# A change to a kernel

A Trainium2 kernel in Tile. Each change is traced through the code before it is run; then its result is given, and at the end why.

## The inputs

From the reference program:

~~~python
D_MODEL = 1024
BATCH = 1
SEQ = 512
DEPTH = 2
GRID_W = 64
CTX_LEN = 256
N_BRANCH = 4
BRANCH_W = D_MODEL // 2
HEAD_DIM = 64
A_HEADS = BRANCH_W // HEAD_DIM
A_KV = 2
W_HEADS = BRANCH_W // HEAD_DIM
W_KV = 2
WINDOW = 128
Q_BLOCK = 128
B_GROUPS = 4
B_GROUP_W = BRANCH_W // B_GROUPS
CHUNK = 128
M_HEADS = 4
M_HD = BRANCH_W // M_HEADS
M_CHUNK = 128
CONV_W = 3
ROPE_THETA = 10000.0
EPS = 1e-6
IN_LAYOUT = (
    ('a_q', A_HEADS * HEAD_DIM), ('a_k', A_KV * HEAD_DIM), ('a_v', A_KV * HEAD_DIM), ('a_gate', BRANCH_W),
    ('w_q', W_HEADS * HEAD_DIM), ('w_k', W_KV * HEAD_DIM), ('w_v', W_KV * HEAD_DIM), ('w_gate', BRANCH_W),
    ('g_u', BRANCH_W), ('g_v', BRANCH_W), ('g_gate', BRANCH_W),
    ('m_qkv', 3 * BRANCH_W), ('m_i', 2 * M_HEADS), ('m_f', 2 * M_HEADS), ('m_o', BRANCH_W), ('m_gate', BRANCH_W),
    ('merge', N_BRANCH * D_MODEL),
)
D_IN = sum(size for _, size in IN_LAYOUT)
kernel_name = 'hybrid_prefix_dit_block'
def setup_inputs(seed: int = 0) -> dict:
    key = jax.random.key(seed)
    ks = jax.random.split(key, 24)
    f32 = jnp.float32
    def nrm(k, shape, s):
        return jax.random.normal(k, shape, f32) * s
    return {
        'x': nrm(ks[0], (BATCH, SEQ, D_MODEL), 1.0),
        'c': nrm(ks[1], (BATCH, D_MODEL), 1.0),
        'ctx': nrm(ks[2], (BATCH, CTX_LEN, D_MODEL), 1.0),
        'c_ctx': nrm(ks[3], (D_MODEL,), 1.0),
        'w_mod': nrm(ks[4], (DEPTH, D_MODEL, 3 * D_MODEL), 0.2 * D_MODEL ** -0.5),
        'b_mod': nrm(ks[5], (DEPTH, 3 * D_MODEL), 0.02),
        'g_pre': 1.0 + nrm(ks[6], (DEPTH, D_MODEL), 0.02),
        'g_post': 1.0 + nrm(ks[7], (DEPTH, D_MODEL), 0.02),
        'w_in': nrm(ks[8], (DEPTH, D_MODEL, D_IN), D_MODEL ** -0.5),
        'a_q_norm': 1.0 + nrm(ks[9], (DEPTH, HEAD_DIM), 0.02),
        'a_k_norm': 1.0 + nrm(ks[10], (DEPTH, HEAD_DIM), 0.02),
        'w_sink': nrm(ks[11], (DEPTH, W_HEADS), 0.5),
        'sg_ln_g': 1.0 + nrm(ks[12], (DEPTH, BRANCH_W), 0.02),
        'sg_ln_b': nrm(ks[13], (DEPTH, BRANCH_W), 0.02),
        'sg_w': nrm(ks[14], (DEPTH, B_GROUPS, CHUNK, CHUNK), CHUNK ** -0.5),
        'sg_b': 1.0 + nrm(ks[15], (DEPTH, B_GROUPS, CHUNK), 0.1),
        'm_conv': nrm(ks[16], (DEPTH, CONV_W, 3 * BRANCH_W), CONV_W ** -0.5),
        'm_b_i': nrm(ks[17], (DEPTH, 2, M_HEADS), 0.1),
        'm_b_f': jnp.linspace(3.0, 6.0, M_HEADS, dtype=f32) + nrm(ks[18], (DEPTH, 2, M_HEADS), 0.1),
        'm_norm': 1.0 + nrm(ks[19], (DEPTH, BRANCH_W), 0.02),
        'w_branch': nrm(ks[20], (DEPTH, N_BRANCH, BRANCH_W, D_MODEL), BRANCH_W ** -0.5),
        'w_out': nrm(ks[21], (DEPTH, D_MODEL, D_MODEL), D_MODEL ** -0.5),
    }
def setup_inputs(seed=0):
    import zlib
    import numpy as np
    out = dict(_drawn_inputs(seed))
    spreads = {}
    factors = {'ctx': 4.364,
     'c_ctx': 4.592,
     'g_pre': 8.0,
     'g_post': 8.0,
     'a_q_norm': 8.0,
     'a_k_norm': 8.0,
     'w_sink': 8.0,
     'sg_ln_g': 8.0,
     'sg_ln_b': 8.0,
     'sg_b': 5.68,
     'm_b_i': 8.0,
     'm_norm': 8.0}
    for name, (base, spread) in spreads.items():
        noise = np.random.default_rng([zlib.crc32(name.encode()), seed]).standard_normal(out[name].shape)
        drawn = base * np.exp(spread * noise) if base else spread * noise
        out[name] = jnp.asarray(drawn.astype(out[name].dtype))
    for name, factor in factors.items():
        out[name] = (out[name] * factor).astype(out[name].dtype)
    return out
~~~

## The kernel

This version passes the check below. Parts that the changes do not touch are left out, as marked.

~~~python
from contextlib import ExitStack
import numpy as np
import concourse.bass as bass
import concourse.tile as tile
from concourse import mybir
from concourse._compat import with_exitstack
F32 = mybir.dt.float32
F32R = mybir.dt.float32r
AF = mybir.ActivationFunctionType
ALU = mybir.AluOpType
AX = mybir.AxisListType
PSUM = bass.MemoryType.PSUM
DRAM = bass.MemoryType.DRAM
D = 1024
KT = 8
XT = 4
NT = 6
NTOK = 768
SEQ = 512
EPS = 1e-6
NEG = -1.0e30
UW = 2176
# ... lines 23 to 45 left out
IN_UNITS = _in_units()
UNIT_POS = {n: i for i, n in enumerate([n for n in IN_UNITS if n != "a_kv"])}
MERGE0 = 6672
OFF = 250
RATIO = ((1.5, 1.3, 1.5), (1.2, 0.4, 1.5))
N2, N3 = 1, 1
LEAD = (2,4)
LAG = 26.0
SIDE_UNITS = ([(0, i) for i in range(8, 12)] + [(1, i) for i in range(8)], [(1, i) for i in range(8, 12)])
SIDE_FROM = (30, 10)
SIDE_RATE = (0.8, 0.6)
SIDE_K = 1
AFTER = {(0, 6): "g_v0", (0, 7): "g_v1", (2, 0): "g_u0", (2, 3): "g_u1"}
FILL_ORDER = (
# ... lines 60 to 63 left out
SPOTS = [{} if "g_v0" in f.split() else AFTER for f in FILL_ORDER]
GROUPS = (((4, 5, 0, 1), (2, 3)), ((0, 1), (2, 3)))
EARLY = [(l, int(n[1]), int(n[3])) for l in range(2) for n in FILL_ORDER[l].split() if n[0] == "t"]
WHOLE = [(l, b, j) for l in range(2) for b in range(4) for j in range(KT) if (l, b, j // 2) not in EARLY]
@with_exitstack
def tile_hybrid_block(ctx, tc, A, out):
    nc = tc.nc
    sy, act, dve, pool, pe = nc.sync, nc.scalar, nc.vector, nc.gpsimd, nc.tensor
    const = ctx.enter_context(tc.tile_pool(name="const", bufs=1))
    xtp = ctx.enter_context(tc.tile_pool(name="xt", bufs=1))
    wp = ctx.enter_context(tc.tile_pool(name="w", bufs=2))
    bigp = ctx.enter_context(tc.tile_pool(name="big", bufs=4))
    mp = ctx.enter_context(tc.tile_pool(name="m", bufs=8))
    vp = ctx.enter_context(tc.tile_pool(name="v", bufs=2))
    tp = ctx.enter_context(tc.tile_pool(name="t", bufs=2))
    yp = ctx.enter_context(tc.tile_pool(name="y", bufs=8))
    ps_s = ctx.enter_context(tc.tile_pool(name="ps_s", bufs=2, space=PSUM))
    ps_b = ctx.enter_context(tc.tile_pool(name="ps_b", bufs=1, space=PSUM))
    ps_d = ctx.enter_context(tc.tile_pool(name="ps_d", bufs=3, space=PSUM))
    dp = ctx.enter_context(tc.tile_pool(name="dram", bufs=1, space=DRAM))
    def S():
        return ps_s.tile([128, 1024], F32, tag="s", name="s")
    def B():
        return ps_b.tile([128, 512], F32, tag="b", name="b")
    def DB():
        return ps_d.tile([128, 512], F32, tag="d", name="d")
    def BIG(shape, dt=F32):
        return bigp.tile(shape, dt, tag="big", name="big")
    def M(n=768, dt=F32):
        return mp.tile([128, n], dt, tag="m", name="m")
    def V6(shape, dt=F32):
        return vp.tile(shape, dt, tag="v", name="v")
    def T1():
        return tp.tile([128, 256], F32, tag="t1", name="t1", bufs=7)
    def ST():
        return tp.tile([128, 512], F32, tag="st", name="st", bufs=3)
    def XS(p=128, n=256):
        return tp.tile([p, n], F32, tag="xs", name="xs", bufs=4)
    def YD(n):
        return yp.tile([128, n], F32, tag="yd", name="yd")
    def YX(n):
        return yp.tile([128, n], F32, tag="yx", name="yx", bufs=12)
    def G48(n=48):
        return yp.tile([128, n], F32, tag="g", name="g", bufs=3)
    def v3(ap, k):
        return ap.rearrange("p (k n) -> p k n", k=k)
    def bc(ap, shape):
        return ap.to_broadcast(shape)
    def rd(ap):
        return ap.bitcast(F32)
    def ctile(name, shape):
        return const.tile(shape, F32, tag=name, name=name)
    cT = const.tile([128, KT, 2], F32, tag="cT", name="cT")
    act.dma_start(out=cT, in_=A["c_both"])
    cth = const.tile([128, KT, 2], F32, tag="cth", name="cth")
# ... lines 119 to 121 left out
    dve.tensor_scalar(cH, cT, 0.5, None, op0=ALU.mult)
    id_raw = ST()[:, :128]
    act.dma_start(out=id_raw, in_=A["c_ident"])
    ident_r = const.tile([128, 128], F32R, tag="ident", name="ident")
# ... lines 126 to 131 left out
    for i in range(2):
        dve.reduce_sum(out=sel[:, i:i + 1], in_=ident[:, i:128:32], axis=AX.X)
    mask, tri = ctile("mask", [128, 2, 128]), ctile("tri", [128, 2, 128])
    cosT, sinT = ctile("cosT", [128, XT, 64]), ctile("sinT", [128, XT, 64])
    ones = const.tile([128, 128], F32, tag="ones", name="ones")
    dve.memset(ones, 1.0)
    mhalf = const.tile([128, 8], F32, tag="mhalf", name="mhalf")
    dve.memset(mhalf, -0.5)
    FIRST = ["a_kv", "a_q0"]
    FILL = [f.split() for f in FILL_ORDER]
    BRANCHES = (0, 1, 3, 2)
    stream = []
    for l in range(2):
        stream += [("in", l, n) for n in FIRST + FILL[l][:1]] + [None] * (len(FILL[l]) - 1)
        for bi, b in enumerate(BRANCHES):
            for j in range(KT):
                if (l, b, j // 2) not in EARLY:
                    stream.append(("br", l, b, j))
                elif j % 2 == 0:
                    stream.append(("bp", l, b, j // 2))
                if (bi, j) in SPOTS[l]:
                    stream.append(("in", l, SPOTS[l][bi, j]))
        stream += [("out", l, i) for _ in GROUPS[l] for i in range(4)]
    def src_of(d):
        if d[0] == "in":
            if d[2] == "a_kv":
                return A["w_akv"][d[1]], 2176
            if d[2][0] == "t":
                return A["w_mg"][EARLY.index((d[1], int(d[2][1]), int(d[2][3])))], 2048
            return A["w_in"][d[1], UNIT_POS[d[2]]], 2048
        if d[0] == "br":
            return A["w_br"][WHOLE.index(d[1:])], 1536
        if d[0] == "bp":
            return A["w_bp"][EARLY.index(d[1:])], 1024
        return A["w_out"][d[1], d[2]], 2048
    ready = {}
    state = {"next": 0}
    def start_load(i):
        src, n = src_of(stream[i])
        hn = n // 2
        def half(j):
            raw = wp.tile([128, UW // 2], F32, tag="wr", name="wr", bufs=3)
            sy.dma_start(out=raw[:, :hn], in_=src[:, j * hn:(j + 1) * hn])
            return raw[:, :hn]
        raws = [half(j) for j in range(2)] if i < 2 else [None, None]
        def split(halves=(0, 1)):
            if 0 in halves:
                ready[i] = tuple(wp.tile([128, UW], F32R, tag=t, name=t) for t in ("wh", "wl"))
            wh, wl = ready[i]
            for j in halves:
                raw = raws[j] if i < 2 else half(j)
                sl = slice(j * hn, (j + 1) * hn)
                act.copy(wh[:, sl], raw)
                dve.tensor_sub(wl[:, sl], raw, rd(wh[:, sl]))
        return split
    def emit_load(i):
        start_load(i)()
    def take(d, ahead=1):
        i = state["next"]
        assert stream[i] == d, (stream[i], d)
        state["next"] = i + 1
        for j in range(i, i + 1 + ahead):
            if j < len(stream) and j not in ready and stream[j] is not None:
                emit_load(j)
        return ready[i]
    def mm(o, l, r, start, stop):
        pe.matmul(o, l, r, start=start, stop=stop)
    modc, sums = {}, {}
    gates = [dp.tile([2, D], F32, name=f"gates{l}") for l in range(2)]
    gate_g, gate_c = {}, {}
    def side(units):
        def load(l, i, half):
            raw = wp.tile([128, UW // 2], F32, tag="wr", name="wr", bufs=3)[:, :1024]
            sy.dma_start(out=raw, in_=A["w_mod"][l, i][:, half * 1024:half * 1024 + 1024])
            return v3(raw, 4)
        sums = None
        for l, i in units:
            ns = 2 if l == 0 or i < 8 else 1
            for half in range(2):
                raw = load(l, i, half)
                yield
                if half == 0:
                    if sums is not None:
                        side_sums(*sums)
                    acc = [T1() for _ in range(ns)]
                    sums = (l, i, acc)
                for k in range(4):
                    kk = 4 * half + k
                    for s in range(ns):
                        if kk == 0:
                            dve.tensor_scalar(acc[s], raw[:, k, :], cH[:, kk, s:s + 1], None, op0=ALU.mult)
                        else:
                            dve.scalar_tensor_tensor(out=acc[s], in0=raw[:, k, :], scalar=cH[:, kk, s:s + 1],
                                                     in1=acc[s], op0=ALU.mult, op1=ALU.add)
                    if k % SIDE_K == SIDE_K - 1 and k < 3:
                        yield
        yield
        side_sums(*sums)
    def side_sums(l, i, acc):
        ns = len(acc)
        pc = DB()
        for s in range(ns):
            for h in range(2):
                mm(pc[:, 2 * s + h:2 * s + h + 1], acc[s][:, h * 128:h * 128 + 128], ones[:, 0:1], True, True)
        if (l, i) in ((1, 0), (0, 8), (1, 8)):
            n = 16 if i == 0 else 8
            raw = const.tile([128, 2, n], F32, tag=f"sums{n}", name="sums", bufs=1)
            bcol = const.tile([128, n], F32, tag=f"bcol{n}", name="bcol", bufs=1)
            gcol = const.tile([128, 8], F32, tag="gcol", name="gcol", bufs=2)
            sy.dma_start(out=bcol, in_=A["b_col"][l][:, 0:16] if n == 16 else A["b_col"][l][:, 16:24])
            sy.dma_start(out=gcol, in_=A["g_pre"][l] if n == 16 else A["g_pcol"][l])
            sums[l, i // 8] = (raw, bcol, gcol)
        raw, bcol, gcol = sums[l, i // 8]
        c = 2 * i if i < 8 else 2 * i - 16
        act.copy(raw[:, :ns, c:c + 2], pc[:, :2 * ns].rearrange("p (s h) -> p s h", s=ns))
        if i == 7:
            dve.tensor_add(raw, raw, bc(bcol.rearrange("p (o n) -> p o n", o=1), [128, 2, 16]))
            mc = modc[l] = const.tile([128, KT, 4], F32, tag="modc", name="modc", bufs=2)
            rv = raw.rearrange("p s (j h) -> p j s h", h=2)
            dve.tensor_copy(mc[:, :, 2:4], rv[:, :, :, 0])
            dve.scalar_tensor_tensor(out=mc[:, :, 0:2], in0=rv[:, :, :, 1], scalar=1.0,
                                     in1=bc(gcol.rearrange("p (n o) -> p n o", o=1), [128, 8, 2]),
                                     op0=ALU.add, op1=ALU.mult)
        elif i == 11:
            raw = raw[:, :ns, :]
            for op, t in ((ALU.add, bcol), (ALU.mult, gcol)):
                dve.tensor_tensor(out=raw, in0=raw, in1=bc(t.rearrange("p (o n) -> p o n", o=1), [128, ns, 8]), op=op)
            pt = DB()
            pe.transpose(pt[:8 * ns, :128], raw.rearrange("p s n -> p (s n)"), ident)
            rows = T1()[:8 * ns, :128]
            act.copy(rows, pt[:8 * ns, :128])
            sy.dma_start(out=gates[l][:ns].rearrange("s (n c) -> (s n) c", n=8), in_=rows)
    def load_gates(l, i):
        if i % 2 == 0:
            g = gate_g[l, i // 2] = M(512)
            sy.dma_start(out=g, in_=bc(gates[l][0:1, i * 256:i * 256 + 512], [128, 512]))
        if l == 0:
            gate_c[i] = XS()
            sy.dma_start(out=gate_c[i], in_=bc(gates[l][1:2, i * 256:i * 256 + 256], [128, 256]))
    def rstd(r, ss, n, cnt, eps, post=1.0):
        dve.tensor_scalar(r, ss, 1.0 / cnt, eps, op0=ALU.mult, op1=ALU.add)
        pool.tensor_tensor(out=r, in0=r, in1=mhalf[:, :n], op=ALU.pow)
        if post != 1.0:
            dve.tensor_scalar(r, r, post, None, op0=ALU.mult)
        return r
    xT = {}
    def new_xT():
        xT["h"] = xtp.tile([128, KT, NTOK], F32R, tag="xh", name="xh")
        xT["l"] = xtp.tile([128, KT, NTOK], F32R, tag="xl", name="xl")
    spare = {}
    def load_mod(i):
        src = A["w_mod"][0, i]
        parts = {2: ((wp, "wh", UW, 8),), 3: ((wp, "wl", UW, 8),), 4: ((vp, "v", 1536, 6), (mp, "m", 768, 2)),
                 5: ((vp, "v", 1536, 6), (mp, "m", 768, 2)),
                 6: ((mp, "m", 768, 3), (mp, "m", 768, 3), (mp, "m", 768, 2))}.get(i, ((bigp, "big", 3072, 8),))
        w = []
        for p, tag, size, n in parts:
            raw = spare.pop(i, None)
            if raw is None:
                raw = p.tile([128, size], F32, tag=tag, name=tag)
            k = len(w)
            sy.dma_start(out=raw[:, :n * 256], in_=src[:, k * 256:(k + n) * 256])
            w += [raw[:, q * 256:q * 256 + 256] for q in range(n)]
        return w
    held = {}
    def prologue():
        bcol = const.tile([128, 16], F32, tag="bcol16", name="bcol", bufs=1)
        gp = const.tile([128, KT], F32, tag="gpre", name="gpre")
        b1 = const.tile([128, KT], F32, tag="b1", name="b1")
        mc = modc[0] = const.tile([128, KT, 4], F32, tag="modc", name="modc", bufs=2)
        for t, src in ((bcol, A["b_col"][0][:, 0:16]), (gp, A["g_pre"][0]), (cosT, A["c_cos"]), (sinT, A["c_sin"]),
                       (mask, A["c_mask"]), (tri, A["c_tri"])):
            pool.dma_start(out=t, in_=src)
        dve.tensor_scalar(b1, bcol[:, 1:16:2], 1.0, None, op0=ALU.add)
        new_xT()
        xx = []
        pm, rows = [], {}
        def sums_of(j):
            ps = pm[j % len(pm)]
            for k in range(KT):
                q = 32 * (k % 4)
                mm(ps[q:q + 32, :256], cP[:, k, :], wm[j][k], k < 4, k >= 4)
        def rows_of(j):
            rows[j] = T1()
            act.copy(rows[j], pm[j % len(pm)][:, :256])
        def column(j):
            ps = pm[j % len(pm)]
            for h in range(2):
                mm(ps[:, 256 + 2 * h:258 + 2 * h], rows[j][:, h * 128:h * 128 + 128], sel, True, True)
            dve.tensor_scalar(mc[:, j, 2:4], ps[:, 256:258], bcol[:, 2 * j:2 * j + 1], None, op0=ALU.add)
            dve.tensor_scalar(mc[:, j, 0:2], ps[:, 258:260], b1[:, j:j + 1], gp[:, j:j + 1],
                              op0=ALU.add, op1=ALU.mult)
        def xa(t):
            return xx[t // 3][:, t % 3, :]
        def squares(t):
            ss = YD(2)
            for h in range(2):
                jk = ST()
                act.activation(jk, xa(t)[:, h * 512:(h + 1) * 512], AF.Square, accum_out=ss[:, h:h + 1])
            s1, r = YD(1), YD(1)
            pool.tensor_tensor(out=s1, in0=ss[:, 0:1], in1=ss[:, 1:2], op=ALU.add)
            pool.tensor_scalar(r, s1, 1.0 / 1024.0, EPS, op0=ALU.mult, op1=ALU.add)
            pool.tensor_tensor(out=r, in0=r, in1=mhalf[:, :1], op=ALU.pow)
            return r
        def turned(t, r):
            dve.tensor_scalar(xa(t), xa(t), r[:, 0:1], None, op0=ALU.mult)
            ps = S()
            for j in range(KT):
                pe.transpose(ps[:, j * 128:(j + 1) * 128], xa(t)[:, j * 128:(j + 1) * 128], ident)
            return ps
        def back(t, ps):
            act.copy(xa(t)[:, 0:384], ps[:, 0:384])
            dve.tensor_copy(xa(t)[:, 384:1024], ps[:, 384:1024])
        def channels(j):
            tmp = M(768)
            js = slice(j * 128, j * 128 + 128)
            for c, o, n, v in ((0, 0, 3, xx[0][:, :, js]), (0, 3, 1, xx[1][:, 0:1, js]), (1, 4, 2, xx[1][:, 1:3, js])):
                act.activation(tmp[:, o * 128:(o + n) * 128].rearrange("p (t q) -> p t q", t=n), v, AF.Identity,
                               bias=mc[:, j, 2 + c:3 + c], scale=mc[:, j, c:c + 1])
            dve.tensor_copy(xT["h"][:, j, :], tmp)
            dve.tensor_sub(xT["l"][:, j, :], tmp, rd(xT["h"][:, j, :]))
        with tc.manual_schedule(engines={mybir.EngineType.PE, mybir.EngineType.Activation, mybir.EngineType.DVE, mybir.EngineType.SP}):
            wm = [load_mod(0)]
            for i in range(2):
                xx.append(BIG([128, 3, D]))
                for t in range(3 * i, 3 * i + 3):
                    sy.dma_start(out=xa(t), in_=A["x"][t] if t < XT else A["ctx"][t - XT])
            split0 = start_load(0)
            wm += [load_mod(i) for i in range(1, 4)]
            wm += [load_mod(i) for i in range(4, 7)]
            pm += [B()]
            sums_of(0)
            wm.append(load_mod(7))
            split1 = start_load(1)
            done = []
            r = squares(0)
            for t in range(NT):
                done.append(turned(t, r))
                if t + 1 < NT:
                    r = squares(t + 1)
                if t == 0:
                    rows_of(0)
                if t > 0:
                    back(t - 1, done[t - 1])
            column(0)
            split0((0,))
            back(NT - 1, done[NT - 1])
            wh, wl = take(("in", 0, "a_kv"), 0)
            w = held["w"] = v3(wh[:, :8 * 272], 8), v3(wl[:, :8 * 272], 8)
            s2, s3 = S(), S()
            acc = [DB(), DB(), DB(), s2[:, 0:512], s2[:, 512:1024]]
            pm += [s3[:, 0:512], s3[:, 512:1024]]
            sums_of(1)
            channels(0)
            rows_of(1)
            column(1)
            split0((1,))
            for j in range(KT):
                for i, (ps, t) in enumerate(zip(acc, TILES)):
                    if i == 2:
                        if j + 2 < KT:
                            sums_of(j + 2)
                        if j + 1 < KT:
                            channels(j + 1)
                        if j + 2 < KT:
                            rows_of(j + 2)
                        if j in (5, 6):
                            split1((j - 5,))
                    if i == 4 and j + 2 < KT:
                        column(j + 2)
                    tok_step(ps, w, 272, t, j)
        for ps, t in zip(acc, TILES):
            held[t] = ps
    TOK_US = 2.65
    def in_unit(l, name):
        n = 272 if name == "a_kv" else 256
        wh, wl = take(("in", l, name), 0 if name == "a_q0" else 1)
        return v3(wh[:, :8 * n], 8), v3(wl[:, :8 * n], 8)
    def tok_mm(w, n, t):
        ps = DB()
        for k in range(KT):
            tok_step(ps, w, n, t, k)
        return ps
    def tok_step(ps, w, n, t, k):
        wh, wl = w
        ts = slice(t * 128, t * 128 + 128)
        h, lo = xT["h"][:, k, ts], xT["l"][:, k, ts]
        mm(ps[:, :n], h, wh[:, k, :n], k == 0, False)
        mm(ps[:, :n], h, wl[:, k, :n], False, False)
        mm(ps[:, :n], lo, wh[:, k, :n], False, k == KT - 1)
    SEGX, SEGC = slice(0, SEQ), slice(SEQ, NTOK)
    def seg_mm(wh, wl, mh, ml, nk, seg):
        ps = DB()
        n = seg.stop - seg.start
        for k in range(nk):
            mm(ps[:, :n], wh(k), mh(k)[:, seg], k == 0, False)
            mm(ps[:, :n], wh(k), ml(k)[:, seg], False, False)
            mm(ps[:, :n], wl(k), mh(k)[:, seg], False, k == nk - 1)
        return ps[:, :n]
    def xh_k(k):
        return xT["h"][:, k, :]
    def xl_k(k):
        return xT["l"][:, k, :]
    def x_seg(w, c, seg):
        wh, wl = w
        cs = slice(c * 128, c * 128 + 128)
        return seg_mm(lambda k: wh[:, k, cs], lambda k: wl[:, k, cs], xh_k, xl_k, KT, seg)
    def seg_us(seg, passes=24):
        return passes * 0.217 * (seg.stop - seg.start) / 512.0
    def rope_tables(g):
        tab = M(512).rearrange("p (s t d) -> p s t d", s=2, t=XT)
        gv = bc(g.rearrange("p (o d) -> p o d", o=1), [128, XT, 64])
        dve.tensor_mul(tab[:, 0], cosT, gv)
        dve.tensor_mul(tab[:, 1], sinT, gv)
        return tab[:, 0], tab[:, 1]
    def evacuate(ps, nh, g):
        n = nh * 64
        e, a = T1()[:, :n], T1()[:, :n]
        act.copy(e, ps[:, :n])
        r = None
        if g is not None:
            act.activation(a, ps[:, :n], AF.Square)
            ss = YD(4)[:, :nh]
            dve.tensor_reduce(out=ss, in_=a.rearrange("p (h d) -> p h d", h=nh), op=ALU.add, axis=AX.X)
            r = rstd(YD(4)[:, :nh], ss, nh, 64.0, EPS)
        return e, a, r
    def rotate(ear, nh, t, g, tabs, copies):
        e, a, r = ear
        shape = [128, nh, 64]
        ev, av = (z.rearrange("p (h d) -> p h d", h=nh) for z in (e, a))
        if r is not None:
            dve.tensor_mul(ev, ev, bc(r.rearrange("p (h o) -> p h o", o=1), shape))
        if t < XT:
            dve.tensor_mul(av, ev, bc(tabs[0][:, t:t + 1, :], shape))
            dve.tensor_mul(ev, ev, bc(tabs[1][:, t:t + 1, :], shape))
            dve.tensor_add(av[:, :, 0:32], av[:, :, 0:32], ev[:, :, 32:64])
            dve.tensor_add(av[:, :, 32:64], av[:, :, 32:64], ev[:, :, 0:32])
            ev, e = av, a
        elif g is not None:
            dve.tensor_mul(ev, ev, bc(g.rearrange("p (o d) -> p o d", o=1), shape))
        st = ST()
        sv = st.rearrange("p (h s d) -> p h s d", h=nh, s=2 * copies)
        f = e.rearrange("p (h o d) -> p h o d", h=nh, o=1).to_broadcast([128, nh, copies, 64])
        act.copy(sv[:, :, 0:copies, :].bitcast(F32R), f)
        dve.tensor_sub(sv[:, :, copies:, :].bitcast(F32R), f, sv[:, :, 0:copies, :])
        return st
    def turn(st, dst, mark, done):
        pt = DB().bitcast(F32R)
        for h in range(4):
            pe.transpose(pt[:, h * 128:(h + 1) * 128], st[:, h * 128:(h + 1) * 128].bitcast(F32R), ident_r)
        act.copy(dst, v3(pt, 4))
        if mark is not None:
            done.add(mark)
    stage2, stage3 = [], []
    def drain(n2, n3):
        while len(stage3) > n3:
            turn(*stage3.pop(0))
        while len(stage2) > n2:
            f, rest = stage2.pop(0)
            stage3.append((f(),) + rest)
    def idle_drain():
        drain(max(0, len(stage2) - 1), max(0, len(stage3) - 1))
    TILES = (4, 5, 0, 1, 2, 3)
    def q_unit(l, name, g, dst, nq, mark, done):
        w = in_unit(l, name)
        qT = BIG([128, 4, NTOK], F32R)
        dst.append(qT)
        tabs = rope_tables(g) if g is not None else (cosT, sinT)
        tiles = [t for t in TILES if t < nq]
        for t in tiles:
            ps = tok_mm(w, 256, t)
            drain(N2, N3)
            ear = evacuate(ps, 4, g)
            stage2.append((lambda ear=ear, t=t: rotate(ear, 4, t, g, tabs, 1),
                           (qT[:, :, t * 128:(t + 1) * 128], mark if t == tiles[-1] else None, done)))
            yield TOK_US + 0.44
    def kv_unit(l, name, g, kT, Vt, after=None):
        w = held.pop("w", None) or in_unit(l, name)
        tabs = rope_tables(g) if g is not None else (cosT, sinT)
        for t in TILES:
            ps = held.pop(t) if t in held else tok_mm(w, 272 if name == "a_kv" else 256, t)
            drain(N2, N3)
            pv = ps[:, 128:256].rearrange("p (h d) -> p h d", h=2)
            act.copy(Vt[:, t, :, 0:64], pv)
            dve.tensor_sub(Vt[:, t, :, 64:128], pv, rd(Vt[:, t, :, 0:64]))
            if after is not None:
                after(t, ps)
            ear = evacuate(ps, 2, g)
            stage2.append((lambda ear=ear, t=t: rotate(ear, 2, t, g, tabs, 2),
                           (kT[:, :, t * 128:(t + 1) * 128], None, None)))
            yield TOK_US + 0.44
    def gate_unit(l, b, i, sgd, segs):
        w = in_unit(l, f"gate{b}_{i}")
        for c in range(2):
            for seg in segs:
                ps = x_seg(w, c, seg)
                idle_drain()
                n = seg.stop - seg.start
                th = ST()
                act.activation(th[:, :n], ps, AF.Tanh, scale=0.5)
                dve.scalar_tensor_tensor(out=th[:, :n], in0=th[:, :n], scalar=1.0, in1=ps,
                                         op0=ALU.add, op1=ALU.mult)
                sy.dma_start(out=sgd[b, 2 * i + c][:, seg], in_=th[:, :n])
                yield seg_us(seg)
    def early_unit(l, name, thd, segs):
        b, i = int(name[1]), int(name[3])
        wh, wl = take(("in", l, name))
        for c in range(2):
            mh, ml = (v3(w[:, c * 1024:c * 1024 + 1024], 8) for w in (wh, wl))
            for seg in segs:
                ps = seg_mm(lambda k: mh[:, k, :], lambda k: ml[:, k, :], xh_k, xl_k, KT, seg)
                idle_drain()
                n = seg.stop - seg.start
                th = ST()
                act.activation(th[:, :n], ps, AF.Tanh, scale=0.5)
                sy.dma_start(out=thd[b, 2 * i + c][:, seg], in_=th[:, :n])
                yield seg_us(seg)
    def mo_unit(l, i, omd, nq):
        w = in_unit(l, f"m_o{i}")
        g = T1()
        sy.dma_start(out=g, in_=bc(A["m_norm"][l, :, i * 256:i * 256 + 256], [128, 256]))
        for t in range(nq):
            ps = tok_mm(w, 256, t)
            idle_drain()
            th = T1()
            act.activation(th, ps[:, :256], AF.Tanh, scale=0.5)
            dve.scalar_tensor_tensor(out=th, in0=th, scalar=1.0, in1=g, op0=ALU.add, op1=ALU.mult)
            sy.dma_start(out=omd[2 * i:2 * i + 2, :, t * 128:(t + 1) * 128].rearrange("h p d -> p h d"), in_=v3(th, 2))
            yield TOK_US
    def m_unit(l, i, zd, res):
        taps = res["taps"]
        w = in_unit(l, f"m{i}")
        for c in range(2):
# ... lines 565 to 567 left out
            for seg in segs:
                ps = x_seg(w, c, seg)
                idle_drain()
                n = seg.stop - seg.start
                zz = ST()[:, :n]
                act.activation(zz, ps, AF.Copy, scale=taps[:, j, 1:2])
                dve.scalar_tensor_tensor(out=zz[:, 1:], in0=ps[:, :n - 1], scalar=taps[:, j, 0:1],
# ... lines 575 to 581 left out
            if r == 2:
                res["done"].add(("M", h))
    def gelu2(dst, ps, acc=None):
        e, sq = T1(), T1()
        act.copy(e, ps)
        act.activation(sq, ps, AF.Square, scale=float(np.sqrt(0.044715)))
        dve.scalar_tensor_tensor(out=sq, in0=sq, scalar=1.0, in1=e, op0=ALU.add, op1=ALU.mult)
        act.activation(sq, sq, AF.Tanh, scale=float(np.sqrt(2.0 / np.pi)))
        dve.scalar_tensor_tensor(out=dst, in0=sq, scalar=1.0, in1=e, op0=ALU.add, op1=ALU.mult, accum_out=acc)
    def spatial(l, ydram, nq, tails, res):
        if res is not None:
# ... lines 593 to 595 left out
            grab(res, "v6")
            rows = V6([128, 2, 768])
            ra, rb = rows[:, 0, :], rows[:, 1, :]
        else:
# ... lines 600 to 606 left out
        sgb = const.tile([128, 4], F32, tag="sgb", name="sgb")
        sy.dma_start(out=sgb, in_=A["sg_b"][l])
        V = BIG([128, NT, 512])
        vsum = const.tile([128, NT, 2], F32, tag="vsum", name="vsum")
# ... lines 611 to 622 left out
        for i in range(2):
            w = in_unit(l, f"g_u{i}")
            for t in range(nq):
# ... lines 626 to 634 left out
                dst = ydram[2, 2 * i:2 * i + 2, :, t * 128:(t + 1) * 128]
                tails.append(lambda v=v, dst=dst: turn_out(v, dst))
                yield TOK_US + 0.22
            if i == 1 and res is not None:
# ... lines 639 to 643 left out
    def turn_out(v, dst):
        pt = DB()
        for g in range(2):
            pe.transpose(pt[:, g * 128:(g + 1) * 128], v[:, g * 128:(g + 1) * 128], ident)
        ys = T1()
        act.mul(ys, pt[:, :256], 0.5)
        sy.dma_start(out=dst.rearrange("g p t -> p g t"), in_=v3(ys, 2))
    def spatial_norm(v, vs, lng, lnb):
        nmu = YD(1)
        dve.tensor_add(nmu, vs[:, 0:1], vs[:, 1:2])
        dve.tensor_scalar(nmu, nmu, -1.0 / 512.0, None, op0=ALU.mult)
        ss = YD(1)
        jk = ST()
        act.activation(jk, v, AF.Square, bias=nmu[:, 0:1], accum_out=ss)
        r = rstd(YD(1), ss, 1, 512.0, 4.0 * EPS)
        dve.scalar_tensor_tensor(out=v, in0=v, scalar=nmu[:, 0:1], in1=lng, op0=ALU.add, op1=ALU.mult)
        dve.scalar_tensor_tensor(out=v, in0=v, scalar=r[:, 0:1], in1=lnb, op0=ALU.mult, op1=ALU.add)
    def spatial_mix(v, sgw, sgb):
        ps = DB()
        for g in range(4):
            gs = slice(g * 128, (g + 1) * 128)
            mm(ps[:, gs], sgw[g], v[:, gs], True, True)
        for g in range(4):
            gs = slice(g * 128, (g + 1) * 128)
            act.activation(v[:, gs], ps[:, gs], AF.Identity, bias=sgb[:, g:g + 1])
    def attend_scores(qT, kv, kT, hl, pair, mode, sc, sink, sums):
        is_x = pair[0] < XT
        Ps = []
        for t in pair:
# ... lines 673 to 682 left out
            else:
# ... lines 684 to 688 left out
                if len(loc) == 3:
                    pieces.append((512, loc[2] * 128, 128))
                n = 256 + 128 * len(loc)
            for (pc, kc, cn) in pieces:
# ... lines 693 to 708 left out
            P = M(n)
            act.activation(P, ps[:, :n], AF.Exp, bias=nm[:, 0:1], scale=sc, accum_out=sm)
            if sink is not None:
                es = YX(1)
                act.activation(es, sink[1], AF.Exp, bias=nm[:, 0:1])
                dve.tensor_add(sm, sm, es)
            Ps.append((P, cols))
            yield 0.0011 * n
        return Ps
    def attend_values(Ps, Vt, kv, pair, mode, yT, hl):
# ... lines 719 to 729 left out
        pv = B()
        done = 0
        total = sum(len(g) for g in groups)
        for g in groups:
# ... lines 734 to 745 left out
            for (j, q0, nq) in g:
                oc = slice(q0 * 128, (q0 + nq) * 128)
                ic = slice(o, o + nq * 128)
                vs = Vt[:, j, kv, :]
                mm(pv[:, oc], vs, ph[:, ic], done == 0, False)
                done += 1
                mm(pv[:, oc], vs, pl[:, ic], False, done == total)
                o += nq * 128
            yield 0.0017 * n
# ... lines 755 to 759 left out
    def attention(l, mode, b, ydram, rsd, res):
# ... lines 761 to 764 left out
        if mode == "W":
            sk = const.tile([128, 16], F32, tag="sink", name="sink")
# ... lines 767 to 793 left out
    def finish_attend(pend, ydram, b, mode):
        Ps, Vt, kv, pair, yT, hl, hp = pend
        yield from attend_values(Ps, Vt, kv, pair, mode, yT, hl)
        if hl % 2 == 1:
            sy.dma_start(out=ydram[b, 2 * kv + hp][:, pair[0] * 128:pair[0] * 128 + 256], in_=yT)
    KAPPA = 0.25 * 128.0 ** -0.5
    ORDER = ([4, 5, 0, 1, 2, 3], [5, 4, 3, 2, 1, 0])
    def gate_setup(l):
        G = const.tile([128, 2, 2, NT, 4], F32, tag="gates", name="gates")
        bia = const.tile([128, 16], F32, tag="gbias", name="gbias")
        sy.dma_start(out=bia, in_=bc(A["m_b"][l], [128, 16]))
        def after(t, ps):
            dve.tensor_add(G[:, :, :, t, :].rearrange("p a d h -> p (a d) h"),
                           ps[:, 256:272].rearrange("p (a h) -> p a h", a=4),
                           bia.rearrange("p (a h) -> p a h", a=4))
        return G, after
    def gate_math(l, G):
# ... lines 811 to 823 left out
        bs = const.tile([128, 48], F32, tag="gb", name="gb")
        bl = const.tile([128, 48], F32, tag="gbl", name="gbl")
# ... lines 826 to 828 left out
        u = const.tile([128, 2, 32], F32, tag="gu", name="gu")
# ... lines 830 to 834 left out
        ca = const.tile([64, 128], F32, tag="gca", name="gca")
        cb = const.tile([64, 128], F32, tag="gcb", name="gcb")
# ... lines 837 to 855 left out
        uc = const.tile([128, 128], F32, tag="guc", name="guc")
# ... lines 857 to 859 left out
        MP = const.tile([128, 2, 32], F32, tag="gmp", name="gmp")
        ML = const.tile([128, 2, 24], F32, tag="gml", name="gml")
# ... lines 862 to 877 left out
        fl2 = const.tile([128, 48], F32, tag="gfl", name="gfl")
        act.activation(fl2, Mt, AF.Exp, scale=-1.0)
        dve.tensor_scalar(fl2, fl2, 2.0, None, op0=ALU.mult)
        wk = const.tile([128, 48], F32, tag="gwk", name="gwk")
# ... lines 882 to 885 left out
        aa = const.tile([128, 48], F32, tag="gaa", name="gaa")
# ... lines 887 to 894 left out
        nmd = dp.tile([2, 4, NT * 128], F32, name=f"nmd{l}")
# ... lines 896 to 899 left out
    def mlstm_prep(h, gm, zd, nq, res):
# ... lines 901 to 932 left out
        W, Q, KW = [], [], []
        n = nq * 128
        for d in range(2):
# ... lines 936 to 947 left out
            dve.tensor_mul(v3(kw, NT), v3(kt, NT),
                           bc(wkc.rearrange("p (c o) -> p c o", o=1), [128, NT, 128]))
            W.append(nm)
            Q.append(qs)
            KW.append(kw)
            yield 1.0
        return va, W, Q, KW, qT
    def mlstm_scan(l, h, gm, pre, omd, nq, ydram):
# ... lines 956 to 958 left out
        C = [None, None]
        for s in range(NT):
# ... lines 961 to 998 left out
            C = Cn
        ss, r = YX(8), YX(8)
        for c in range(nq):
            jk = XS(128, 128)
            act.activation(jk, H[:, c * 128:(c + 1) * 128], AF.Square, accum_out=ss[:, c:c + 1])
        rstd(r[:, :nq], ss[:, :nq], nq, 128.0, EPS, 0.5)
        for c in range(nq):
            cs = slice(c * 128, (c + 1) * 128)
# ... lines 1007 to 1016 left out
    def dense(l, ydram, sgd, thd, zd, omd, res, units):
        nq = NT if l == 0 else XT
        segs = [SEGX, SEGC] if l == 0 else [SEGX]
        for name in units:
            if name in ("a_kv", "w_kv"):
# ... lines 1022 to 1025 left out
                kT = BIG([128, 4, NTOK], F32R)
                Vt = V6([128, NT, 2, 128], F32R)
                res[name[0].upper()] = (kT, Vt, [])
                if name == "a_kv":
                    gq = const.tile([128, 64], F32, tag="gq", name="gq")
                    gk = const.tile([128, 64], F32, tag="gk", name="gk")
# ... lines 1032 to 1039 left out
            elif name[1:3] == "_q":
# ... lines 1041 to 1043 left out
                yield from q_unit(l, name, res["gq"] if m == "A" else None, res[m][2], nq,
                                  (m, int(name[3])), res["done"])
            elif name[:2] == "g_":
                if name == "g_v0":
# ... lines 1048 to 1056 left out
            elif name.startswith("m_o"):
                yield from mo_unit(l, int(name[3]), omd, nq)
                res["done"].add(("O", int(name[3])))
            elif name[0] == "m":
                i = int(name[1])
                if i == 0:
                    taps = const.tile([128, 12, 3], F32, tag="taps", name="taps")
# ... lines 1064 to 1066 left out
    CHAINS = (("w_kv", "w_q0", "w_q1"), ("m_o0", "m_o1"), ("g_v0", "g_v1", "g_u0", "g_u1"), ("m0", "m1", "m2", "m3", "m4", "m5"))
    def needs(name):
        return int(name[:2] == "w_" or name == "g_v0"), int(name in ("w_kv", "g_v0"))
    def pick(left, cur, res):
        since = res["clock"] - LAG
        held = [res[w] + sum(n for at, x, n in res["late"] if x == w and at > since) + c
                for w, c in zip(("big", "v6"), needs(cur))]
        able = [n for n in left if not any(n in c and any(m in left for m in c[:c.index(n)]) for c in CHAINS)]
        for n in able:
            if all(not b or h + b <= ROOM[w] for b, h, w in zip(needs(n), held, ("big", "v6"))):
                return n
        return able[0]
# ... lines 1079 to 1100 left out
    def mixers(l, ydram, rsd, zd, omd, res):
# ... lines 1102 to 1105 left out
        yield from attention(l, "W", 1, ydram, rsd, res)
        res["done"].add("W end")
        res["phase"] = 2
        pre = None
# ... lines 1110 to 1139 left out
    ROOM = {"big": 4, "v6": 2}
    def fits(res, c):
        if c[0] == "need":
            return c[1] in res["done"]
        return res[c[1]] + c[2] <= ROOM[c[1]]
    def release(res, what, n):
        res[what] -= n
        res["late"].append((res["clock"], what, n))
    def grab(res, what):
        res[what] += 1
        assert res[what] <= ROOM[what]
    def interleave(X, Dn, res, ratio):
        credit = 0.0
        held = None
# ... lines 1154 to 1191 left out
    def merge(l, ydram, rsd, sgd, thd):
# ... lines 1193 to 1198 left out
        zs = {}
        done = False
        for bi, b in enumerate(BRANCHES):
            gh, gl = BIG([128, 4, NTOK], F32R), BIG([128, 4, NTOK], F32R)
# ... lines 1203 to 1215 left out
            for j in range(KT):
                if bi == 0 and j in (0, 2, 4):
                    zt = V6([128, 2, NTOK]) if j < 4 else BIG([128, 4, NTOK])
                    zb += [zt[:, i, :] for i in range(2 if j < 4 else 4)]
                z = zb[j]
# ... lines 1221 to 1252 left out
                if bi == 3 and j < 6:
# ... lines 1254 to 1256 left out
                    elif j in (2, 4):
                        pt = V6([128, 2, NTOK], F32R)
                        parts = [pt[:, i, :] for i in range(2)]
                    elif j > 1:
# ... lines 1261 to 1264 left out
                if (bi, j) in SPOTS[l]:
                    while next(gating) is not None:
                        pass
                    done = SPOTS[l][bi, j] == "g_u1"
                elif done and tails:
                    tails.pop(0)()
        pt = BIG([128, 4, NTOK], F32R)
# ... lines 1272 to 1275 left out
    def split_z(z, parts, n):
        h, lo = parts.pop(0), parts.pop(0)
        act.copy(h[:, :n], z[:, :n])
        dve.tensor_sub(lo[:, :n], z[:, :n], rd(h[:, :n]))
        return h, lo
    def finish(l, zs, xdram):
        OB = (DB, DB, DB, B)
        sst = const.tile([128, NT, 4], F32, tag="sst", name="sst")
# ... lines 1284 to 1289 left out
        for grp in GROUPS[l]:
            for u in range(4):
# ... lines 1292 to 1294 left out
                for t in grp:
# ... lines 1296 to 1305 left out
                    if place[t][0] == len(obs):
                        obs.append(BIG([128, 3, D]))
                    o = obs[place[t][0]][:, place[t][1], :]
                    g = gate_c[u] if t >= XT else gate_g[l, u // 2][:, (u % 2) * 256:(u % 2) * 256 + 256]
                    dve.tensor_mul(o[:, us], ps[:, :256], g)
                    jk = T1()
                    act.activation(jk, ps[:, :256], AF.Square, accum_out=sst[:, t, u:u + 1])
                    if u == 3:
                        xn = finish_tile(l, t, o, sst, xdram)
                        if l == 0:
                            late.append(lambda t=t, xn=xn: next_x(t, xn))
        return late
    def finish_tile(l, t, o, sst, xdram):
        s1 = YD(1)
        dve.reduce_sum(out=s1, in_=sst[:, t, :], axis=AX.X)
        r = rstd(YD(1), s1, 1, 1024.0, 16.0 * EPS)
        if l == 0:
            src = A["x"][t] if t < XT else A["ctx"][t - XT]
# ... lines 1324 to 1326 left out
        for h in range(2):
            hs = slice(h * 512, h * 512 + 512)
            x = ST()
            sy.dma_start(out=x, in_=src[:, hs])
            dve.scalar_tensor_tensor(out=o[:, hs], in0=o[:, hs], scalar=r[:, 0:1], in1=x, op0=ALU.mult, op1=ALU.add)
# ... lines 1332 to 1335 left out
        if t < XT:
            sy.dma_start(out=xdram[t], in_=o)
        ss = YD(1)
        act.activation(S(), o, AF.Square, accum_out=ss)
        r = rstd(YD(1), ss, 1, 1024.0, EPS)
        if si:
            dve.tensor_scalar(o, o, r[:, 0:1], None, op0=ALU.mult)
# ... lines 1343 to 1363 left out
    xdram = dp.tile([XT, 128, D], F32, name="x1")
    prologue()
    for l in range(2):
        ydram = dp.tile([4, 4, 128, NTOK], F32, name=f"yd{l}")
        sgd = dp.tile([4, 4, 128, NTOK], F32, name=f"sg{l}")
        omd = dp.tile([4, 128, NTOK], F32, name=f"om{l}")
        zd = dp.tile([12, 128, NTOK], F32, name=f"z{l}")
        rsd = dp.tile([2, 8, NTOK if l == 0 else SEQ], F32, name=f"rs{l}")
        thd = dp.tile([4, KT, 128, NTOK], F32, name=f"th{l}")
        res = {"done": set(), "big": 0, "v6": 0, "clock": 0.0, "late": [], "phase": 0}
        ga, gb = (dense(l, ydram, sgd, thd, zd, omd, res, [n]) for n in FIRST)
        steps = FIRST0 if l == 0 else FIRST1
# ... lines 1376 to 1388 left out
_OUTS = [((4, 128, 1024), "float32")]
# ... lines 1390 to 1397 left out
    def tiles(w, k):
        return c(w.reshape(k, 128, w.shape[-1]).transpose(1, 0, 2)).reshape(128, -1)
# ... lines 1400 to 1455 left out
def kernel(**inputs):
# ... lines 1457 to 1460 left out
    for name, a in _layout(inputs).items():
        a = np.ascontiguousarray(a)
        arrays[f"in_{name}_dram"] = a
        aps[name] = nc.dram_tensor(f"in_{name}_dram", a.shape, mybir.dt.from_np(a.dtype), kind="ExternalInput").ap()
    shape, dtype = _OUTS[0]
    out = nc.dram_tensor("out_0_dram", shape, mybir.dt.from_np(np.dtype(dtype)), kind="ExternalOutput").ap()
# ... lines 1467 to 1471 left out
~~~

## The check

Each version is built for the chip and then run in the instruction-level simulator with its race detector on. The run must end, and the outputs must be finite and agree with the reference within bounds. A version can fail by a data race, a semaphore race, a deadlock, NaN or inf, wrong values, a read of memory that it has not written, or a refusal by the build. The simulator fills memory that was never written with NaN and refuses most reads of bytes that still belong to an earlier tile. Tile gives a tile its slot at its first write; tiles of one tag take their slots in the order in which the code first writes them, while other ready work may be reordered; a deadlock over slots is found when the kernel is built.

## Change 1, to the kernel above

~~~diff
--- before.py
+++ after.py
@@ -324,13 +324,9 @@
         def xa(t):
             return xx[t // 3][:, t % 3, :]
         def squares(t):
-            ss = YD(2)
-            for h in range(2):
-                jk = ST()
-                act.activation(jk, xa(t)[:, h * 512:(h + 1) * 512], AF.Square, accum_out=ss[:, h:h + 1])
-            s1, r = YD(1), YD(1)
-            pool.tensor_tensor(out=s1, in0=ss[:, 0:1], in1=ss[:, 1:2], op=ALU.add)
-            pool.tensor_scalar(r, s1, 1.0 / 1024.0, EPS, op0=ALU.mult, op1=ALU.add)
+            ss, r = YD(1), YD(1)
+            act.activation(jk, xa(t), AF.Square, accum_out=ss)
+            pool.tensor_scalar(r, ss, 1.0 / 1024.0, EPS, op0=ALU.mult, op1=ALU.add)
             pool.tensor_tensor(out=r, in0=r, in1=mhalf[:, :1], op=ALU.pow)
             return r
         def turned(t, r):
@@ -364,6 +360,7 @@
             wm.append(load_mod(7))
             split1 = start_load(1)
             done = []
+            jk = V6([128, D])
             r = squares(0)
             for t in range(NT):
                 done.append(turned(t, r))
~~~

### Trace

1. The diff, hunk by hunk.
 - Hunk 1, `squares(t)`: the two half-row Square activations, their `ST()` scratch (tag "st"), the two-column `ss = YD(2)`, `s1` and the Pool add are removed. In their place are `ss, r = YD(1), YD(1)` and one `act.activation(jk, xa(t), AF.Square, accum_out=ss)` over 1024 columns. The Pool `tensor_scalar` now reads `ss`.
 - Hunk 2: `jk = V6([128, D])` before `r = squares(0)`. This is a tile of pool "v", tag "v", `bufs=2`, 4096 bytes per partition.

2. Name and shape. `jk` is a local of `prologue`, and `squares` is a closure in it that now only reads the name. It is bound before the first call, `r = squares(0)`. `xa(t)` is `xx[t // 3][:, t % 3, :]`, that is [128, 1024], equal to `jk`. Both are SBUF fp32, and the accumulator is [128, 1]. The Trainium skill's "ScalarE: Activation LUTs" page gives a 64K free-dim limit for SBUF, so 1024 is legal. This closes.

3. Value. The old code summed two 512-column sums; the new one sums all 1024 in the accumulator. The following `1.0 / 1024.0, EPS` and `ALU.pow` by -0.5 are unchanged. `ss` is written by ACT before Pool reads it, with Tile supplying the wait. The difference is rounding order only. This closes.

4. Space and small tags. "v" already holds 1536-column tiles (`raw = p.tile([128, size], ...)` with size 1536, 6144 bytes), so 1024 columns do not enlarge the slot. "yd" goes from three tiles per call to two, out of 8 slots, and "st" use shrinks. This closes.

5. Who else holds tag "v" when `jk` is first written? `vp` is `tc.tile_pool(name="v", bufs=2)`. In `load_mod`, `4: ((vp, "v", 1536, 6), (mp, "m", 768, 2))` and the same for 5. `spare = {}` has no printed insertion, so `spare.pop(i, None)` gives None and both calls allocate. `wm += [load_mod(i) for i in range(4, 7)]` comes before `jk`. The sequence on tag "v" is:
 - `wm[4]`, first written by its `sy.dma_start`: slot 0;
 - `wm[5]`, likewise: slot 1;
 - `jk`, first written by the activation in `squares(0)`: third, so it needs slot 0 or 1 back.
 Nothing printed uses "v" earlier, and that could only make matters tighter.

6. When does `wm[4]` release its slot? The release depends on all its accessors. Its readers are the matmuls of `sums_of(4)`: `mm(ps[q:q + 32, :256], cP[:, k, :], wm[j][k], ...)`; k = 0..5 read the "v" part, k = 6, 7 the "m" part. The calls of `sums_of` are `sums_of(0)` before the tile loop, `sums_of(1)` after it, and `sums_of(j + 2)` in the final loop. So `sums_of(2)` is at j = 0, `sums_of(4)` at j = 2, `sums_of(5)` at j = 3 and `sums_of(7)` at j = 5. Slot 0 frees at j = 2 of the last loop, slot 1 at j = 3.

7. Could PE run `sums_of(4)` earlier than written? The whole stretch is inside `tc.manual_schedule(engines={...PE, ...Activation, ...DVE, ...SP})`, which names PE and ACT, so by its name their order is as the code gives it. Even apart from that, `sums_of(4)` writes `pm[4 % 3]`, the same bank as `sums_of(1)`, which in turn waits for `rows_of(1)` and `column(1)` to read the earlier result.

8. The chain for the first trip, t = 0:
 - ACT: Square into `jk` waits for a "v" slot, so for PE's `sums_of(4)` or `sums_of(5)`.
 - Pool: `tensor_scalar` and `pow` wait for `ss`.
 - DVE: `dve.tensor_scalar(xa(t), xa(t), r[:, 0:1], ...)` in `turned(0, r)` waits for `r`.
 - PE: `pe.transpose(ps[...], xa(t)[...], ident)` waits for that DVE write.
 - PE order: `sums_of(0)`, the transposes of t = 0..5, `sums_of(1)`, then `sums_of(2)` to `sums_of(4)`.
 PE is stopped at the first transpose, and `sums_of(4)` stands behind it. The circle closes: `jk` waits for `sums_of(4)`, which waits for the transposes, which wait for the Square into `jk`. Trips t = 1..5 are never reached.

9. Does data also force the order? `sums_of(4)` at j = 2 follows `channels(0)`, `channels(1)` and `channels(2)` on ACT, all behind the blocked Square in ACT order; `rows_of(1)`, needed before bank 1 is reused, is an ACT copy behind it too. So ACT blocks the release a second way.

10. Remaining places: six writes of one `jk` are all on ACT and nobody reads it, so no other engine is involved. There is nothing further there.

11. Weighing: the values, shapes and space hold, but both "v" slots belong to `wm[4]` and `wm[5]` until matmuls that lie behind the first use of `jk`. The cycle does not depend on timing and is met when slots are assigned, at build. The forecast is a deadlock.

Verdict before the run: it deadlocks (chance of passing: 3 in 100).

### Result

The version deadlocked.

~~~text
DeadlockException: Deadlock detected!
Tile gu_15978 (needed by I-15979, InstMemset from kernel.py::827) is waiting for a slot of tag 'gu' (without tag= or offset=, a tile's tag is its name) of pool 'const' (bufs=1); all of that tag's slots are held by gu_4265.
Tile gmp_16023 (needed by I-16025, InstMemset from kernel.py::859) is waiting for a slot of tag 'gmp' (without tag= or offset=, a tile's tag is its name) of pool 'const' (bufs=1); all of that tag's slots are held by gmp_4340.
Tile v_181 (needed by I-184, InstActivation from kernel.py::328) is waiting for a slot of tag 'v' (without tag= or offset=, a tile's tag is its name) of pool 'v' (bufs=2); all of that tag's slots are held by v_152, v_156.
Tile wr_179 (needed by I-180, InstDMACopy from kernel.py::174) is waiting for a slot of tag 'wr' (without tag= or offset=, a tile's tag is its name) of pool 'w' (bufs=3); all of that tag's slots are held by wr_142, wr_144, wr_177.
Tile bcol_6995 (needed by I-6997, InstDMACopy from kernel.py::241) is waiting for a slot of tag 'bcol16' of pool 'const' (bufs=1); all of that tag's slots are held by bcol_117.
Tile gq_13471 (needed by I-13473, InstDMACopy from kernel.py::1029) is waiting for a slot of tag 'gq' (without tag= or offset=, a tile's tag is its name) of pool 'const' (bufs=1); all of that tag's slots are held by gq_582.
Tile gk_13472 (needed by I-13474, InstDMACopy from kernel.py::1030) is waiting for a slot of tag 'gk' (without tag= or offset=, a tile's tag is its name) of pool 'const' (bufs=1); all of that tag's slots are held by gk_583.
Tile gbias_13476 (needed by I-13477, InstDMACopy from kernel.py::801) is waiting for a slot of tag 'gbias' (without tag= or offset=, a tile's tag is its name) of pool 'const' (bufs=1); all of that tag's slots are held by gbias_587.
[cut]
~~~

## Trying a fix

Steps 5 to 8 found it: v_181, needed by the activation at line 328, is `jk`; v_152 and v_156 are the tiles of `wm[4]` and `wm[5]`. The scratch needs 1024 columns already held: the unloaded tail of `wm[1]`'s "big" tile. The message is cut.

~~~diff
--- before.py
+++ after.py
@@ -354,4 +354,5 @@
                     sy.dma_start(out=xa(t), in_=A["x"][t] if t < XT else A["ctx"][t - XT])
             split0 = start_load(0)
+            raw1 = spare[1] = BIG([128, 3 * D])
             wm += [load_mod(i) for i in range(1, 4)]
             wm += [load_mod(i) for i in range(4, 7)]
@@ -361,5 +362,5 @@
             split1 = start_load(1)
             done = []
-            jk = V6([128, D])
+            jk = raw1[:, 2 * D:]
             r = squares(0)
             for t in range(NT):
~~~

`load_mod(1)` pops the supplied tile and loads columns 0 to 2047; Square writes only 2048 to 3071. The "big" order stays `wm[0]`, two `xx`, `wm[1]`, `wm[7]`, so no slot or space is added. The tile now lives until `squares(5)` and `sums_of(1)`, which follows it, and its load needs no later work. What remains is a small risk from the single-sum rounding or from a left-out use of `spare`; a pass is likely. Chance of passing: 91 in 100.

The patched version passed the check.

The pass confirms that the scratch in the unloaded columns of `wm[1]`'s tile breaks the cycle and that the single-sum Square stays within bounds; the patched version was not run on a chip. The patch cures the fault and keeps the whole change. It holds that "big" slot no longer than before: `sums_of(1)` already came after `squares(5)`, because PE's order puts it behind the transposes of t = 5, which wait for `squares(5)`. The two hunks work only together.

## Why change 1 failed

The section on the check gives the rule: a tile takes its slot at its first write, and a slot comes back only when every accessor of its holder is done, as step 6 says. When all slots are held, a first write therefore must not be one that the last accessors of every holder wait for, through data or through an engine's fixed order.

Before the change, the printed prologue wrote no third tile of tag "v" there: the scratch was `ST()`, a tag that held no preloaded weights.

On a chip. The build stops while the instructions are being ordered, so no program exists and nothing reaches a chip.

The trace in hindsight. The forecast was right. Step 8 decided it, and steps 5 and 6 supply its numbers, which recount. Step 7 reads the meaning of `tc.manual_schedule` from its name, a guess, but its bank argument does not need it, and step 9 adds a second ordering through ACT. The trace did not foresee the other waits that the message lists, such as the one on tag `wr`; they are likely consequences of the same stop. The patched version passed with the scratch moved off tag "v" and the Square otherwise unchanged, which bears out the trace's findings on value and shape in steps 2 and 3.

To carry over. When a tile is added to a tag whose slots are all held at that point, list the tag's first writes in code order and check that at least one current holder can finish all its accesses without waiting for the new tile's write.
